# A change to a kernel

A Trainium2 kernel in raw Bass. Each change is traced through the code before it is run; then its result is given, and at the end why.

## The inputs

From the reference program:

~~~python
D_MODEL = 1024
BATCH = 1
SEQ = 512
DEPTH = 2
GRID_W = 64
CTX_LEN = 256
EPS = 1e-6
CONV_DIM = 512
CONV_WIDTH = 31
MLSTM_HEADS = 4
MLSTM_QK = 64
MLSTM_V = 128
MLSTM_CHUNK = 64
AB_SIZES = (CONV_DIM, CONV_DIM, MLSTM_HEADS * MLSTM_QK, MLSTM_HEADS * MLSTM_QK,
            MLSTM_HEADS * MLSTM_V, MLSTM_HEADS * MLSTM_V, 4 * MLSTM_HEADS)
AB_IN = sum(AB_SIZES)
AB_OUT = CONV_DIM + MLSTM_HEADS * MLSTM_V
MLA_HEADS = 16
MLA_Q_LORA = 512
MLA_KV_LORA = 256
MLA_NOPE = 64
MLA_ROPE = 32
MLA_V = 64
MLA_QK = MLA_NOPE + MLA_ROPE
MLA_IN = MLA_Q_LORA + MLA_KV_LORA + MLA_ROPE
ROPE_BASE = 10000.0
ATTN_BLOCK = 128
FFN_DIM = 2816
FFN_CONV_WIDTH = 3
DA_HEADS = 4
DA_HEAD_DIM = 64
DA_V_DIM = 2 * DA_HEAD_DIM
DA_QK = 2 * DA_HEADS * DA_HEAD_DIM
DA_WIDTH = DA_HEADS * DA_V_DIM
DIL_GROUPS = ((128, 1), (512, 4), (2048, 16))
DB_HEADS = 8
DB_HEAD_DIM = 64
DB_WIDTH = DB_HEADS * DB_HEAD_DIM
N_BRANCH = 2
FFN_HIDDEN = -(-8 * D_MODEL // (3 * 256)) * 256
Q_BLOCK = 128
def setup_inputs(seed=0):
    out = dict(first_inputs(seed))
    for name, value in second_inputs(seed + 1).items():
        if name != "x":
            out[name + "_2"] = value
    return out
def setup_inputs(seed=0):
    import zlib
    import numpy as np
    out = dict(_drawn_inputs(seed))
    spreads = {}
    factors = {'ab_ln_b': 4.162,
     'mla_q_norm': 8.0,
     'mla_q_gain': 8.0,
     'mla_k_gain': 8.0,
     'ffn_conv_b': 4.343}
    for name, (base, spread) in spreads.items():
        noise = np.random.default_rng([zlib.crc32(name.encode()), seed]).standard_normal(out[name].shape)
        drawn = base * np.exp(spread * noise) if base else spread * noise
        out[name] = jnp.asarray(drawn.astype(out[name].dtype))
    for name, factor in factors.items():
        out[name] = (out[name] * factor).astype(out[name].dtype)
    return out
~~~

## The kernel

This version passes the check below. Parts that the changes do not touch are left out, as marked.

~~~python
from contextlib import ExitStack
import concourse.bass as bass
import numpy as np
from concourse import mybir
F32 = mybir.dt.float32
F32R = mybir.dt.float32r
ACT = mybir.ActivationFunctionType
ALU = mybir.AluOpType
AX_X = mybir.AxisListType.X
P = 128
D = 1024
KD = D // P
T, C = 512, 256
TC = T + C
SLOTS = 3
# ... lines 16 to 21 left out
CT = 4
# ... lines 23 to 26 left out
LAYERS = 2
# ... lines 28 to 57 left out
G_QKVO = [_take(13), _take(13)]
G_ABOUT = [_take(KD), _take(KD)]
G_FFN = [_take(FFN_CHUNKS)]
G_MLA = [_take(7), _take(3)]
G_HEADS = _take(HEADS_A * 6 // KD)
G_MLAOUT = _take(KD)
G_FFN.append(_take(FFN_CHUNKS))
G_DIFF, G_DIL, G_MERGE, G_OUT = [], [], [], []
for _l in range(LAYERS):
    G_DIFF.append(_take(3 * HEADS_D))
    G_DIL.append(_take(9 * 4))
    G_MERGE.append(_take(3 * KD))
    G_OUT.append(_take(KD))
# ... lines 71 to 85 stand in the diff
CM = {n: i * P for i, n in enumerate(("ident", "ones", "upto", "from", "mask_f", "mask_b", "flip"))}
N_CM = len(CM) * P
NORMS = ["mix_lat", "mix_ctx", "ln_lat", "ln_ctx", "ffn_lat", "ffn_ctx", "mla_lat", "mla_ctx", "cq", "ckv_ctx", "ckv_lat", "mla_ffn"]
NORMS += [f"{w}{l}" for l in range(LAYERS) for w in ("mixpre", "mixpost", "ffnpre", "ffnpost")]
_k = {"ln_lat": CT, "ln_ctx": CT, "cq": 4, "ckv_ctx": 2, "ckv_lat": 2}
N_KT = [_k.get(n, KD) for n in NORMS]
N_BASE = [sum(N_KT[:i]) for i in range(len(NORMS))]
N_OUT = [sum(k for k, n in zip(N_KT[:i], NORMS) if "post" not in n) for i in range(len(NORMS))]
ARENA = 13300
def program(nc, stream, ada, xT, cT, cond, lam, pcol, cmat, trope, brope, bmask, out):
    with ExitStack() as ctx:
        def sb(name, shape, dt=F32):
            return ctx.enter_context(nc.sbuf_tensor(name, shape, dt))
        def sem(name):
            return ctx.enter_context(nc.semaphore(name))
        x = sb("x", [P, KD, T])
        xc = sb("xc", [P, KD, C])
        with nc.sbuf_tensor("under", [P, 4, KD * T], F32) as under:
# ... lines 104 to 108 left out
        pc = sb("pc", [P, N_PCOL])
        cm = sb("cm", [P, N_CM])
        mod = sb("mod", [P, LAYERS * ADA_M, 2])
# ... lines 112 to 116 left out
        cond_pad = sb("cond_pad", [P, KD, 32])
        lam_junk = sb("lam_junk", [P, 64])
        with nc.sbuf_tensor("arena", [P, ARENA], F32) as arena:
# ... lines 120 to 125 left out
        bank = [pB[:, 0:512], pB[:, 512:1024], pB2[:, :]]
        pS = ctx.enter_context(nc.psum_tensor("pS", [P, 1024], F32))
        pT = ctx.enter_context(nc.psum_tensor("pT", [P, 1024], F32))
        pO = ctx.enter_context(nc.psum_tensor("pO", [P, 512], F32))
# ... lines 130 to 143 left out
        lam_in = flat(attT)[:, 1024:1024 + LAYERS * 256]
        def col(name, i=0, parts=slice(0, P)):
            return pc[parts, _cols[name] + i:_cols[name] + i + 1]
        def dcol(name, i):
            return pc[:, bass.ds(v(i + _cols[name]), 1)]
        def modd(layer, part, kt, stream_):
            return mod[:, bass.ds(v(kt + (layer * ADA_M + part * KD)), 1), stream_:stream_ + 1].rearrange("p a b -> p (a b)")
        def modc(layer, part, kt, stream_):
            return mod[:, layer * ADA_M + part * KD + kt, stream_:stream_ + 1]
        def dyn(j, n, base=0):
            return bass.ds(v(j * n + base), n)
        ident, ones = cm[:, CM["ident"]:CM["ident"] + P], cm[:, CM["ones"]:CM["ones"] + P]
        def const(name, rows=P, cols=P):
            return cm[0:rows, CM[name]:CM[name] + cols]
        consts_in = sem("consts_in")
        rope_in = sem("rope_in")
        raw_full = [sem(f"raw_full{s}") for s in range(SLOTS)]
        hi_ready = sem("hi_ready")
        lo_ready = sem("lo_ready")
        chunk_done = sem("chunk_done")
# ... lines 164 to 170 stand in the diff
        nt_ready, nhi_ready, nlo_ready = sem("nt_ready"), sem("nhi_ready"), sem("nlo_ready")
        mean_sum, centred = sem("mean_sum"), sem("centred")
        conv_ready, gelu_ready, act_hi, act_lo = sem("conv_ready"), sem("gelu_ready"), sem("act_hi"), sem("act_lo")
        dve_step, act_step, dve_link = sem("dve_step"), sem("act_step"), sem("dve_link")
        gates_sum, gates_in, gates_log, logf_ready = sem("gates_sum"), sem("gates_in"), sem("gates_log"), sem("logf_ready")
        prefix_sum, u_ready = sem("prefix_sum"), sem("u_ready")
        guard_ready = sem("guard_ready")
        hs_sq, hs_scaled, hs_turned, hs_val, hs_hi, hs_lo = (sem("hs_sq"), sem("hs_scaled"), sem("hs_turned"), sem("hs_val"),
                                                             sem("hs_hi"), sem("hs_lo"))
        padded = sem("padded")
        s_ready, nm_ready, e_ready, pt_ready, ptc_act, ptc_dve, pv_ready, o_ready = (
            sem("s_ready"), sem("nm_ready"), sem("e_ready"), sem("pt_ready"), sem("ptc_act"), sem("ptc_dve"),
            sem("pv_ready"), sem("o_ready"))
# ... lines 184 to 213 left out
        def wt(s, kt, c0=0, c1=P):
            return w_hi[:, s, kt * P + c0:kt * P + c1], w_lo[:, s, kt * P + c0:kt * P + c1]
        def rows(hi, lo, width, kt, c0, c1, base=0):
# ... lines 217 to 223 left out
        def pe_first_chunks(pe, g, count, ready, src, width, n, kts=KD):
            for e in range(count):
                pe_wait_chunk(pe, g + e)
            for kt in range(kts):
                pe.wait_ge(*ready(kt))
                for e in range(count):
# ... lines 230 to 246 left out
        ctx_bank = [pT[:, 0:C], pT[:, 512:512 + C], pO[:, 0:C]]
        def act_square(act, name, kt, src, n, ready=None):
# ... lines 249 to 285 left out
        def dve_norm_tile(dve, name, kt, src, n, width, gain, shift, dst):
# ... lines 287 to 297 left out
            if kt >= 1:
# ... lines 299 to 304 left out
                else:
                    dve.scalar_tensor_tensor(lo, nt[:, k % 3, 0:n], shift(k), hi.bitcast(F32), ALU.add, ALU.subtract
                                             ).then_inc(nlo_ready, 1)
        def dve_norm(dve, name, src, n, width, gain, shift=None, dst=None):
            for kt in range(N_KT[NORMS.index(name)] + 1):
                dve_norm_tile(dve, name, kt, src, n, width, gain, shift, dst)
        def pe_square_sum(pe, name, kt, n):
            c = NORMS.index(name)
            if kt == 0 and c:
                pe.wait_ge(rt_ready, c)
            pe.wait_ge(sq_ready, N_BASE[c] + kt + 1)
            pe.matmul(pS[:, 0:n], ones, sq[:, kt % 2, 0:n], start=(kt == 0), stop=(kt == N_KT[c] - 1)).then_inc(sq_used, 1)
        def pe_norm(pe, name, n):
            for kt in range(N_KT[NORMS.index(name)]):
                pe_square_sum(pe, name, kt, n)
        def normed(name):
            return lambda kt: (nlo_ready, N_OUT[NORMS.index(name)] + kt + 1)
# ... lines 322 to 373 stand in the diff
        vm = view(6384, 6, HEADS_M * (V_M + 1))
        sig_o = view(9480, HEADS_M, TC)
        sq_junk = view(12552, 5 * P)
        vfeat = [flat(attA)[:, i * 512:i * 512 + 512] for i in range(2)]
        sig_g = [nt[:, i, :] for i in range(3)]
        grow = flat(attT)[0:40, 0:TC]
        prefix = [flat(attA)[0:56, 1024 + i * 192:1216 + i * 192] for i in range(2)]
        carry, carry_col = flat(attA)[0:1, 1408:1464], flat(attA)[0:56, 1464:1465]
        gt, ga = small[:, 128:224], small[:, 224:320]
        bcum, u_ = small[:, 320:368], small[:, 368:416]
        ncm, guard = small[:, 416:464], small[:, 464:512]
        cmx, cm_back, bplus = small[:, 128:176], small[:, 176:200], small[:, 224:272]
        den6, rden6, ss, rss = small[:, 44:50], small[:, 50:56], small[:, 56:62], small[:, 62:68]
# ... lines 387 to 411 left out
        qraw = [view(4096, T), under[:, 1, free + TC:free + TC + T]]
        kraw = [view(4608, TC), under[:, 1, free:free + TC]]
# ... lines 414 to 418 left out
        hsq = [under[:, 2, 0:T + TC], under[:, 0, free:free + T + TC]]
        hrt = under[:, 3, 0:T + TC]
# ... lines 421 to 425 left out
        def pe_out(pe, g0, src, width, n, kts=KD, ready=None):
# ... lines 427 to 445 left out
        def act_out(act, g0, made=2):
            items(act, KD + 2 - made, SLOTS, lambda m: act_hi_part(act, m + (g0 + made)))
        def dve_residual(dve, g0, m, dst, n, layer, part, stream_):
            dve.wait_ge(chunk_done, done(m + g0))
            dve.scalar_tensor_tensor(dst[:, m, :], bank[(m + g0) % SLOTS][:, 0:n], modc(layer, part, m, stream_), dst[:, m, :],
                                     ALU.mult, ALU.add).then_inc(evac[(m + g0) % SLOTS], 1)
# ... lines 452 to 517 left out
        def dve_joint_ffn(dve):
            for p, (j0, nj) in enumerate(PIECES):
# ... lines 520 to 522 left out
                def body(j):
# ... lines 524 to 528 left out
                    dve.tensor_scalar(cl, gpad[:, s, 1:1 + T], w[1], dcol("ffn_b", j), ALU.mult, ALU.add)
                    dve.tensor_scalar(cc, gpad_c[:, s, 1:1 + C], w[1], dcol("ffn_b", j), ALU.mult, ALU.add).then_inc(dve_step, 1)
                    dve.wait_ge(dve_step, v(j * 2 + 1))
                    dve.scalar_tensor_tensor(cl, gpad[:, s, 0:T], w[0], cl, ALU.mult, ALU.add)
                    dve.scalar_tensor_tensor(cc, gpad_c[:, s, 0:C], w[0], cc, ALU.mult, ALU.add).then_inc(dve_step, 1)
                    dve.wait_ge(dve_step, v(j * 2 + 2))
                    dve.scalar_tensor_tensor(cl, gpad[:, s, 2:2 + T], w[2], cl, ALU.mult, ALU.add)
                    dve.scalar_tensor_tensor(cc, gpad_c[:, s, 2:2 + C], w[2], cc, ALU.mult, ALU.add).then_inc(conv_ready, 1)
# ... lines 537 to 545 left out
                def out_body(m):
# ... lines 547 to 550 left out
                    dve.scalar_tensor_tensor(xm, bank[g % SLOTS][:, 0:T], modd(0, 5, m, 0), xm, ALU.mult, ALU.add)
                    dve.scalar_tensor_tensor(cm_, ctx_bank[g % SLOTS], modd(0, 5, m, 1), cm_, ALU.mult, ALU.add
# ... lines 553 to 598 left out
        def dve_ffn(dve, call, n, conv, layer, out_body):
            for p, (j0, nj) in enumerate(PIECES):
# ... lines 601 to 603 left out
                def body(j):
# ... lines 605 to 607 left out
                    if conv:
# ... lines 609 to 611 left out
                        dve.tensor_scalar(cj, gpad[:, s, 1:1 + n], w[1], dcol("ffn_b", j + layer * F_TILES), ALU.mult, ALU.add
                                          ).then_inc(dve_step, 1)
                        dve.wait_ge(dve_step, v(J * 2 + 1))
                        dve.scalar_tensor_tensor(cj, gpad[:, s, 0:n], w[0], cj, ALU.mult, ALU.add).then_inc(dve_step, 1)
                        dve.wait_ge(dve_step, v(J * 2 + 2))
                        dve.scalar_tensor_tensor(cj, gpad[:, s, 2:2 + n], w[2], cj, ALU.mult, ALU.add).then_inc(conv_ready, 1)
# ... lines 618 to 628 left out
        def residual_body(dve, dst, n, layer, stream_):
            def body(p, g0, m):
                dve.wait_ge(chunk_done, done(m + g0))
                xm = dst[:, dyn(m, 1), :].rearrange("p a b -> p (a b)")
                dve.scalar_tensor_tensor(xm, bank[(m + g0) % SLOTS][:, 0:n], modd(layer, 5, m, stream_), xm,
                                         ALU.mult, ALU.add).then_inc(evac[(m + g0) % SLOTS], 1)
            return body
        def f_body(dve):
            def body(p, g0, m):
# ... lines 638 to 641 left out
                else:
                    dve.tensor_tensor(fm, bank[(m + g0) % SLOTS][:, :], fm, ALU.add).then_inc(evac[(m + g0) % SLOTS], 1)
# ... lines 644 to 709 left out
        def dve_gates(dve, link):
# ... lines 711 to 738 left out
            dve.sem_inc(carried, 1)
# ... lines 740 to 748 left out
            dve.tensor_tensor(bplus, bcum, cmx, ALU.add).then_inc(bplus_ready, 1)
        NTOK = (T, C)
        CONVS = [(0, j) for j in range(CT)] + [(1, j) for j in range(CT)]
        diag = [under[:, j // 2, 2048 + j % 2 * TAPS * 32:2048 + (j % 2 + 1) * TAPS * 32] for j in range(CT)]
# ... lines 753 to 755 left out
        sq_ln = [under[:, 3, i * 512:i * 512 + 512] for i in range(2)]
        rt_ln, rstd_ln = under[:, 3, 1024:1536], under[:, 3, 1536:2048]
# ... lines 758 to 762 left out
        def dve_diag(dve):
            dve.tensor_reduce(stack, ident.rearrange("p (r m) -> p m r", m=32), AX_X, ALU.add).then_inc(stack_ready, 1)
            dve.wait_ge(stack_ready, 1)
            dve.wait_ge(chunk_done, done(G_QKVO[0] + 12))
            for j in range(CT):
                w = pc[:, _cols["conv_w"] + j * TAPS:_cols["conv_w"] + (j + 1) * TAPS]
                dve.tensor_tensor(diag[j].rearrange("p (k m) -> p k m", m=32), stack.unsqueeze(1).broadcast_to([P, TAPS, 32]),
                                  w.unsqueeze(2).broadcast_to([P, TAPS, 32]), ALU.mult).then_inc(diag_ready, 1)
        def pe_conv(pe, x):
            s, j = CONVS[x]
# ... lines 773 to 784 left out
        def pe_conv_sum(pe, x):
            s, j = CONVS[x]
# ... lines 787 to 794 left out
        def act_conv(act, x):
            n = NTOK[CONVS[x][0]]
# ... lines 797 to 802 left out
        def act_conv_out(act, x):
            s, j = CONVS[x]
            act.wait_ge(conv_sum, x + 1)
            act.activation(u_at(s)(j), pB[:, x % 2 * 512:x % 2 * 512 + NTOK[s]], ACT.Identity, bias=col("conv_b", j)).then_inc(conv_out, 1)
        def dve_conv(dve, x):
            n = NTOK[CONVS[x][0]]
# ... lines 809 to 850 left out
        def dve_ln_centre(dve, s):
            n = NTOK[s]
            dve.wait_ge(mean_sum, s + 1)
            for kt in range(CT):
                dve.scalar_tensor_tensor(u_at(s)(kt), bank[2][:, 0:n], -1.0 / (CT * P), u_at(s)(kt), ALU.mult, ALU.add).then_inc(centred, 1)
# ... lines 856 to 865 left out
        SCANS = 2 * HEADS_M
        STEPS = 6 * SCANS
# ... lines 868 to 870 left out
        expo = [flat(attT)[:, i * TC:(i + 1) * TC] for i in range(2)] + [under[:, 0, 1024:1024 + TC]]
        hflat = [under[:, 2, 0:TC], hsum[:, :, :].rearrange("p a b -> p (a b)")]
# ... lines 873 to 886 left out
        def pe_slot_free(pe, item):
            i = ITEMS.index(item) - 2
            if i < 0:
                pe.wait_ge(conv_ca, len(CONVS))
                pe.wait_ge(conv_cd, len(CONVS))
# ... lines 892 to 926 left out
        def pe_values_step(pe, m):
            q, kt = divmod(m, 6)
            d, h = q % 2, q // 2
            pe.wait_ge(ml_p, m + 1)
            if kt == 0:
                if q:
                    pe.wait_ge(ml_ev, q)
                else:
                    pe.wait_ge(conv_out, len(CONVS))
            began = set() if kt == 0 else {0, 1}
            for a, b in queries(d, kt):
                for t in range(a, b):
                    p = place(d, t)
                    last = pe.matmul(acc[:, p // 3, p % 3, :], expo[m % 3][:, t * P:(t + 1) * P], v_at(kt, h),
# ... lines 941 to 970 stand in the diff
            for i in range(10, 13):
                pe.wait_ge(*ev(G_QKVO[1] + i))
            pe.wait_ge(vm_copied, 2 * HEADS_M)
            for x in range(len(CONVS)):
# ... lines 975 to 980 stand in the diff
                    pe_ln_squares(pe, 0)
            pe_conv_sum(pe, len(CONVS) - 1)
            pe_item(pe, ("N", 0))
            pe_ln_mean(pe, 1)
            pe_item(pe, ("S", 0))
            pe_ln_squares(pe, 1)
            pe.wait_ge(rt_ready, NORMS.index("ln_ctx") + 1)
            at = ITEMS.index(("S", 0)) + 1
            for m in range(STEPS):
# ... lines 990 to 1004 stand in the diff
            for e in range(2):
                pe_wait_chunk(pe, g + e)
            for kt in range(KD):
                if kt == CT:
                    pe_item(pe, ("F", HEADS_M - 1))
                if kt < CT:
                    pe.wait_ge(nlo_ready, N_OUT[NORMS.index("ln_lat")] + kt + 1)
                else:
                    pe.wait_ge(hs_lo, 2 * (kt - CT) + 2)
                for e in range(2):
                    s = (g + e) % SLOTS
                    last = pe_three(pe, bank[s][:, 0:T], [(wt(s, kt), rows(*H, T, kt, 0, T))], kt == 0, kt == KD - 1)
                    if kt == KD - 1:
# ... lines 1018 to 1057 left out
        def act_mlstm(act):
            for x in range(len(CONVS)):
# ... lines 1060 to 1064 left out
            act_conv_out(act, len(CONVS) - 1)
            act.wait_ge(bplus_ready, 1)
            act.activation(guard, bplus, ACT.Exp, scale=-1.0).then_inc(guard_ready, 1)
            act_bias_rows(act, 0)
            act_ln_root(act, 1)
            act_ln_silu(act, 0)
            act_ln_silu(act, 1)
            act.preload_act_table_set(LN_EXP)
            for m in range(STEPS):
                q, kt = divmod(m, 6)
                act_weights(act, m)
                if kt == 2 and q % 2 == 0 and q:
                    act_head_sums(act, q // 2 - 1)
                if kt == 4 and q % 2 == 0 and q:
                    act_head_high(act, q // 2 - 1)
# ... lines 1080 to 1086 stand in the diff
            act.wait_ge(hs_lo, 2 * HEADS_M - 2)
            for kt in range(CT):
                act_ln_high(act, 1, kt, B, C)
            act_head_high(act, HEADS_M - 1)
        def link_on(s):
            count = [0]
            def link(eng, ins):
                count[0] += 1
                ins.then_inc(s, 1)
                eng.wait_ge(s, count[0])
            return link
        def dve_bias_diag(dve, q):
            dve.wait_ge(ml_nb, q + 1)
            dve.tensor_tensor(ndiag[q % 2].rearrange("p (a b) -> p a b", b=P), nbig[q % 2].rearrange("p (a b) -> p a b", b=P),
                              const("mask_b" if q % 2 == 0 else "mask_f").unsqueeze(1).broadcast_to([P, 6, P]), ALU.add).then_inc(ml_nd, 1)
# ... lines 1102 to 1109 left out
        def dve_scan_end(dve, link, q):
# ... lines 1111 to 1120 left out
            if d == 0:
                if h >= 2:
                    dve.wait_ge(hs_lo, 2 * (h - 1))
                dve.tensor_tensor(hflat[h % 2].rearrange("p (b t e) -> p b t e", b=2, e=P), acc[:, :, :, 0:V_M],
                                  r3.unsqueeze(3).broadcast_to([P, 2, 3, P]), ALU.mult).then_inc(ml_ev, 1)
            else:
                dve.wait_ge(ml_ev, q)
                for p, t in enumerate(ORDER[1]):
                    last = dve.scalar_tensor_tensor(hs[:, t, :], acc[:, p // 3, p % 3, 0:V_M], rden6[:, p:p + 1], hs[:, t, :], ALU.mult, ALU.add)
                last.then_inc(ml_ev, 1)
        def dve_head_scale(dve, h):
            hs = hflat[h % 2].rearrange("p (a b) -> p a b", b=P)
            dve.wait_ge(hs_sq, h + 1)
            dve.tensor_tensor(hs, hs, rss.unsqueeze(2).broadcast_to([P, 6, P]), ALU.mult).then_inc(hs_scaled, 1)
        def dve_head_value(dve, h):
            dve.wait_ge(hs_turned, h + 1)
            dve.scalar_tensor_tensor(hflat[h % 2], half_of("F", h)[:, 0:TC], col("head_gain", h), sig_o[:, h, :], ALU.mult, ALU.mult
                                     ).then_inc(hs_val, 1)
        def dve_head_low(dve, h):
            o = CT + h
            dve.wait_ge(hs_hi, 2 * h + 1)
            dve.tensor_tensor(h_lo[:, o * T:o * T + T], hflat[h % 2][:, C:TC], h_hi[:, o * T:o * T + T].bitcast(F32), ALU.subtract).then_inc(hs_lo, 1)
            dve.wait_ge(hs_hi, 2 * h + 2)
            dve.tensor_tensor(b_lo[:, o * C:o * C + C], hflat[h % 2][:, 0:C], b_hi[:, o * C:o * C + C].bitcast(F32), ALU.subtract).then_inc(hs_lo, 1)
# ... lines 1145 to 1150 stand in the diff
            dve_bias_diag(dve, 0)
            dve_ln_centre(dve, 1)
            dve_ln_scale(dve, 1)
            for m in range(STEPS):
                q, kt = divmod(m, 6)
                h = q // 2 - 1
                even = q % 2 == 0 and q
# ... lines 1158 to 1165 stand in the diff
                    dve_head_scale(dve, h)
                if kt == 4 and q + 1 < SCANS:
# ... lines 1168 to 1177 stand in the diff
            for kt in range(2, CT):
                dve_ln_low(dve, 0, kt, H, T)
            dve_head_value(dve, HEADS_M - 1)
            dve_head_low(dve, HEADS_M - 1)
            for kt in range(CT):
                dve_ln_low(dve, 1, kt, B, C)
        SRC = ((H, T), (B, C))
        def pe_glu(pe, s, first=0):
            items(pe, 2 * CT - first, SLOTS, lambda m: pe_chunk(pe, m + G_GLU[s], *SRC[s], NTOK[s]), first)
        def pe_qkvo(pe, s):
            src, width = SRC[s]
            for i in range(13):
                pe_chunk(pe, G_QKVO[s] + i, src, width, NTOK[s])
# ... lines 1191 to 1273 left out
        def pe_PV(pe, a, values, nv):
# ... lines 1275 to 1277 left out
            for k, val in enumerate(values):
                last = pe.matmul(pO[:, 0:nv], attT[:, a % 2, k * P:(k + 1) * P], val, start=(k == 0), stop=(k == len(values) - 1))
            last.then_inc(pv_ready, 1)
        def dve_M(dve, a, nk, scale, mask=None):
# ... lines 1282 to 1285 left out
            else:
                dve.sem_inc(scores_seen, 1)
                dve.wait_ge(e_ready, v(a + 1))
                dve.sem_inc(scores_seen, 1)
                dve.tensor_tensor_reduce(attA[:, q, 0:nk], score[q][:, 0:nk], mask, scale, -3e38, ALU.add, ALU.max,
# ... lines 1291 to 1318 left out
        HQ, HK, HC = (bank[0], pS[:, 0:512]), (bank[1], pS[:, 512:1024]), (bank[2][:, 0:C], pO[:, 0:C])
        def g_heads(i, c):
            return i * SLOTS + (G_HEADS + c)
        def pe_mla_heads(pe):
# ... lines 1323 to 1329 left out
            def body(i):
# ... lines 1331 to 1362 left out
                pe.sem_inc(chunk_done, 1)
# ... lines 1364 to 1437 left out
        def dve_mla_heads(dve):
# ... lines 1439 to 1446 left out
            dve.tensor_tensor(kr[r, C:TC], kr[r, C:TC], mt1[r, :], ALU.add).then_inc(kr_step, 1)
# ... lines 1448 to 1450 left out
            def raw(i, e):
# ... lines 1452 to 1465 left out
                dve.tensor_tensor(qr_[r, :], qr_[r, :], mt1[r, :], ALU.add).then_inc(hq_step, 1)
# ... lines 1467 to 1474 left out
            def body(i):
# ... lines 1476 to 1484 left out
                for step, k in unit_steps(UA):
# ... lines 1486 to 1491 left out
                    elif step == "O":
                        t = k % TB
                        dve_O(dve, a0 + k, lambda a, r: dve.tensor_scalar(o_all[:, t, dyn(n, 64)], pO[:, e % 2 * 64:e % 2 * 64 + 64], r, None, ALU.mult
# ... lines 1495 to 1647 left out
        def pe_weighted(pe, l, u, t):
# ... lines 1649 to 1663 left out
            if diff(u):
                for b in range(TB):
                    o = t % 2 * T + b * P
                    last = pe.matmul(pO[:, 0:P], at[:, o:o + P], vals[:, 0, b, :], start=(b == 0), stop=(b == TB - 1))
            else:
                for c in range(2):
                    for b in range(2):
                        o = c * T + b * P
                        pe.matmul(pO[:, halves(c)], at[:, o:o + P], vals[:, 0, (t + b) % TB, halves(c)], start=(b == 0), stop=False)
                    for gi in (1, 2):
                        for j in range(4):
                            o = c * T + (gi + 1) * P + 32 * j
                            last = pe.matmul(pO[32 * j:32 * j + 32, halves(c)], at[:, o:o + 32], vals[:, gi, j, halves(c)],
                                             start=False, stop=(gi == 2))
            last.then_inc(pair_v, 1)
        def pe_finish(pe, l, u):
# ... lines 1680 to 1683 left out
            for t in range(TB):
                last = pe.transpose(pO[:, t * P:(t + 1) * P], od[u % 2][:, t, :], ident)
# ... lines 1686 to 1774 left out
        def act_finish(act, l, u):
# ... lines 1776 to 1778 left out
            else:
                act.wait_ge(o_turned, KD + l * TURNS + u + 1)
                act.activation(b_hi[:, slot(u) * T:(slot(u) + 1) * T], pO[:, :], ACT.Copy).then_inc(o_hi, 1)
# ... lines 1782 to 1816 left out
        def dve_rope(dve, link, l, k):
# ... lines 1818 to 1828 left out
            if windowed:
                a, b = (m.rearrange("p (q j h i) -> p h q j i", q=TB, j=4, h=2) for m in (knat, qsw[r % 2]))
                win = dst.rearrange("p (q h j i) -> p h q j i", q=TB, j=4, h=2)
                dve.tensor_tensor(win[:, 1], a[:, 0], b[:, 0], ALU.add)
                dve.tensor_tensor(win[:, 0, 1:TB], a[:, 1, 0:TB - 1], b[:, 1, 0:TB - 1], ALU.add)
                dve.tensor_tensor(win[:, 0, 0], a[:, 1, TB - 1], b[:, 1, TB - 1], ALU.add).then_inc(rope_done, 1)
            else:
                dve.tensor_tensor(dst, dst, qsw[r % 2], ALU.add).then_inc(rope_done, 1)
        def dve_maxima(dve, link, l, u, t):
# ... lines 1838 to 1843 left out
            else:
                dve.sem_inc(scores_seen, 1)
                dve.wait_ge(pair_e, n)
                dve.sem_inc(scores_seen, 1)
                for c in range(2):
                    last = dve.tensor_tensor_reduce(flat(attA)[:, each(c)], pS[:, each(c)], masks[:, t, :], 64 ** -0.5, -3e38,
                                                    ALU.add, ALU.max, mx[:, o + c:o + c + 1])
                link(dve, last)
                dve.tensor_scalar(nm[:, o:o + 2], mx[:, o:o + 2], -1.0, None, ALU.mult).then_inc(pair_m, 1)
        def dve_combine(dve, link, l, u, t):
# ... lines 1854 to 1860 left out
            dve.scalar_tensor_tensor(e_[:, each(0)], e_[:, each(1)], ratio, e_[:, each(0)], ALU.mult, ALU.add).then_inc(pair_c, 1)
# ... lines 1862 to 1866 left out
        def dve_outputs(dve, link, l, u, t):
# ... lines 1868 to 1874 left out
            if diff(u):
                dve.tensor_scalar(od[u % 2][:, t, :], pO[:, 0:P], rsum[:, o:o + 1], None, ALU.mult).then_inc(pair_o, 1)
            else:
                dve.tensor_tensor(od[u % 2][:, t, :].rearrange("p (a b) -> p a b", a=2), pO[:, 0:P].rearrange("p (a b) -> p a b", a=2),
                                  rsum[:, o:o + 2].unsqueeze(2).broadcast_to([P, 2, 64]), ALU.mult).then_inc(pair_o, 1)
        def dve_scale(dve, l, u):
            F = diff_no(l, u)
            dve.wait_ge(o_sq, F * 3 + 3)
            dve.tensor_tensor(od[u % 2], od[u % 2], orss.unsqueeze(2).broadcast_to([P, TB, P]), ALU.mult).then_inc(o_scaled, 1)
        def dve_value(dve, l, u):
            dve.wait_ge(o_turned, KD + l * TURNS + u + 1)
            if diff(u):
                dve.tensor_scalar(of, pO[:, :], col("subln", l), 1.0 - lambda_init(l), ALU.mult, ALU.mult).then_inc(o_val, 1)
        def dve_finish(dve, l, u):
            dve.wait_ge(o_hi, KD + l * TURNS + u + 1)
            o = slice(slot(u) * T, (slot(u) + 1) * T)
            dve.tensor_tensor(b_lo[:, o], of if diff(u) else pO[:, :], b_hi[:, o].bitcast(F32), ALU.subtract).then_inc(o_lo, 1)
# ... lines 1892 to 1931 left out
        def second(m):
            return pS[:, 0:T] if m == KD - 1 else pO[:, :]
# ... lines 1934 to 1969 left out
        def dve_merge(dve, l):
            for m in range(KD):
# ... lines 1972 to 1983 left out
                dve.tensor_tensor(f[:, m, :], tm[:, 0, :], tm[:, 1, :], ALU.add).then_inc(merged, 1)
# ... lines 1985 to 1997 left out
        def dve_post(dve, name, l, gain, before):
            c = NORMS.index(name)
            dve.wait_ge(rstd_ready, c + 1)
            for kt in range(KD + 1):
# ... lines 2002 to 2006 left out
                if kt >= 1:
                    k = kt - 1
                    dve.wait_ge(nt_ready, N_BASE[c] + k + 1)
                    dve.tensor_tensor(x[:, k, :], x[:, k, :], nt[:, k % 3, :], ALU.add).then_inc(x_ready, 1)
# ... lines 2011 to 2017 left out
        def _(sp):
            for dst, src in ((pc[:, :], pcol), (cm[:, :], cmat), (x[:, :, :], xT), (xc[:, :, :], cT),
# ... lines 2020 to 2026 left out
            for k in range(ADA_FIRST):
                sp.dma_start(ada_place(k), ada[k]).then_inc(ada_first[k], 16)
# ... lines 2029 to 2032 left out
            for s in range(SLOTS):
                sp.dma_start(spare[s], ada[ADA_FIRST + s]).then_inc(ada_in[s], 16)
            turns = (n_ada - ADA_FIRST) // SLOTS
            with sp.Fori(1, turns) as r:
                for s in range(SLOTS):
                    sp.wait_ge(ada_used, r * SLOTS + (ADA_FIRST + s - SLOTS + 1))
                    sp.dma_start(spare[s], ada[r * SLOTS + (ADA_FIRST + s)]).then_inc(ada_in[s], 16)
            for k in range(ADA_FIRST + turns * SLOTS, n_ada):
                s = (k - ADA_FIRST) % SLOTS
                sp.wait_ge(ada_used, k - SLOTS + 1)
                sp.dma_start(spare[s], ada[k]).then_inc(ada_in[s], 16)
# ... lines 2044 to 2049 left out
            for kt in range(KD):
                sp.wait_ge(x_ready, (2 * LAYERS - 1) * KD + kt + 1)
# ... lines 2052 to 2057 left out
                pool.tensor_tensor(w_lo[:, s, :], w_raw[:, s, :], w_hi[:, s, :].bitcast(F32), ALU.subtract
                                   ).then_inc(lo_ready, 1)
            with pool.Fori(0, G_ALL // SLOTS) as r:
                for s in range(SLOTS):
                    lo_part(r * SLOTS + s, s)
            for g in range(G_ALL // SLOTS * SLOTS, G_ALL):
                lo_part(g, g % SLOTS)
        @block.tensor
        def _(pe):
            pe.sem_inc(chunk_done, SLOTS)
            pe.sem_inc(pt_ready, 2)
            pe.sem_inc(pv_ready, CR)
            pe.wait_ge(consts_in, 96)
            pe.wait_ge(silu_done, 1)
# ... lines 2072 to 2080 stand in the diff
            pe.wait_ge(nlo_ready, norm_done("mix_ctx"))
            pe_glu(pe, 1)
            pe_qkvo(pe, 0)
            pe_qkvo(pe, 1)
            pe_mlstm(pe)
            pe_about(pe)
            pe.wait_ge(hs_lo, 2 * HEADS_M)
            pe.wait_ge(nlo_ready, norm_done("ln_ctx"))
            pe_out_sums(pe, G_ABOUT[1], B, C, C, KD, None, "ffn_ctx")
            pe_joint_ffn(pe)
            pe_mla_in(pe)
            pe_norm(pe, "cq", T)
            pe_norm(pe, "ckv_ctx", C)
            pe_norm(pe, "ckv_lat", T)
# ... lines 2095 to 2097 left out
            for l in range(LAYERS):
# ... lines 2099 to 2105 left out
        def _(act):
            act.sem_inc(ptc_act, 1)
            act.sem_inc(e_ready, 2)
            act.wait_ge(consts_in, 96)
            act.wait_ge(cond_zero, 1)
            act.activation(cond_pad[:, :, 0:2], cond_sb[:, :].rearrange("p (a b) -> p a b", b=2), ACT.Silu).then_inc(silu_done, 1)
# ... lines 2112 to 2151 left out
            act.wait_ge(lam_sums, 2 * LAYERS)
            act.activation(lam_s, lam_s, ACT.Exp).then_inc(lam_exp, 1)
            ft = tile_of(f)
            for l in range(LAYERS):
# ... lines 2156 to 2168 left out
        def _(dve):
            for b in range(SLOTS):
                dve.sem_inc(evac[b], 1)
            dve.sem_inc(conv_ready, SLOTS)
            dve.sem_inc(act_lo, SLOTS)
            dve.sem_inc(ptc_dve, 1)
            dve.sem_inc(o_ready, 2)
            dve.sem_inc(hq_ready, 1)
            dve.sem_inc(hq_step, 1)
            link = link_on(dve_link)
            dve.memset(cond_pad[:, :, :], 0.0).then_inc(cond_zero, 1)
            dve.wait_ge(consts_in, 96)
            for l in range(LAYERS):
                for e in range(2):
                    o = l * 256 + e * 128
# ... lines 2184 to 2192 stand in the diff
            dve.memset(vm.rearrange("p a (h e) -> p (a h) e", e=V_M + 1)[:, :, V_M:V_M + 1], 1.0).then_inc(padded, 1)
            dve.wait_ge(padded, 1)
            xt, xct = tile_of(x), tile_of(xc, C)
            def mods(l, part, s):
                return lambda kt: modc(l, part, kt, s)
            def pad_gates(n, count):
                dve.memset(gpad[:, :, 0:1], 0.0)
                dve.memset(gpad[:, :, n + 1:n + 2], 0.0).then_inc(padded, 1)
                dve.wait_ge(padded, count)
            dve_norm(dve, "mix_lat", xt, T, T, mods(0, 1, 0), mods(0, 0, 0), (*H, 0))
            dve_norm(dve, "mix_ctx", xct, C, C, mods(0, 1, 1), mods(0, 0, 1), (*B, 0))
            dve_glu(dve, 0)
            dve_glu(dve, 1)
# ... lines 2206 to 2231 left out
            for l in range(LAYERS):
# ... lines 2233 to 2236 left out
            for l in range(LAYERS):
# ... lines 2238 to 2244 left out
                dve_post(dve, f"ffnpost{l}", l, "ffn_post", 2 * l + 1)
def chunk(w, cols=P):
    k, n = w.shape
    c = np.zeros((P, KD, P), w.dtype)
    c[:, :k // P, :n] = w.reshape(k // P, P, n).transpose(1, 0, 2)
    return c.reshape(P, KD * P)
# ... lines 2251 to 2263 left out
def weight_stream(a):
# ... lines 2265 to 2283 left out
    for h0 in range(0, HEADS_A, 4):
        for h in (h0, h0 + 2):
            pair = np.zeros((P, KD, P), uq.dtype)
            for e in range(2):
                pair[:, e * 4:e * 4 + 4] = uq[:, (h + e) * QK_A + WITH_PARTNERS].reshape(4, P, P).transpose(1, 0, 2)
            out.append(pair.reshape(P, KD * P))
        out.append(np.concatenate([ukv[:, h * P:(h + 1) * P].reshape(2, P, P).transpose(1, 0, 2) for h in range(h0, h0 + 4)], 1
                                  ).reshape(P, KD * P))
    out += columns(a["mla_w_out"][0])
    out += ffn_chunks(a["ffn_w_in"][1], a["ffn_w_out"][1])
    for l in range(LAYERS):
# ... lines 2295 to 2305 left out
                out += gate(m + 2)
        out += columns(a["w_out_2"][l])
        out += ffn_chunks(a["w_gate_up_2"][l], a["w_down_2"][l])
    assert len(out) == G_ALL
    return np.stack(out)
def feature_columns(a):
    p = np.zeros((P, N_PCOL), np.float32)
    def put(name, w):
        p[:, _cols[name]:_cols[name] + w.shape[1]] = w
    def cols_of(w):
        return w.reshape(-1, P).T
    put("ada_b", cols_of(a["ada_b"]))
    put("conv_w", a["ab_conv_w"][0].reshape(TAPS, CT, P).transpose(2, 1, 0).reshape(P, CT * TAPS))
# ... lines 2319 to 2326 stand in the diff
    put("ffn_b", cols_of(a["ffn_conv_b"]))
    p[0:8, _cols["gate_row"]], p[32:40, _cols["gate_row"]] = a["ab_gate_bias"][0][:8], a["ab_gate_bias"][0][8:]
    for n, k in (("mix_pre", "norm_mix_pre_2"), ("mix_post", "norm_mix_post_2"), ("ffn_pre", "norm_ffn_pre_2"), ("ffn_post", "norm_ffn_post_2"),
                 ("subln", "subln_g_2")):
        put(n, cols_of(a[k]))
    return p
def shape_constants():
    i = np.arange(P)
    cm = np.zeros((P, N_CM), np.float32)
    def put(name, m):
        cm[:m.shape[0], CM[name]:CM[name] + m.shape[1]] = m
    put("ident", np.eye(P))
    put("ones", np.ones((P, P)))
# ... lines 2340 to 2350 left out
    tok = np.arange(T).reshape(TB, P // 4, 4).transpose(0, 2, 1).reshape(T)
# ... lines 2352 to 2355 left out
    by_tile = tok.reshape(TB, 4, 2, P // 8)
    half = [by_tile[h // 2, :, h % 2, :].reshape(-1) for h in range(2 * TB)]
    window = [np.concatenate([half[2 * j - 1], half[2 * j]]) for j in range(TB)]
    mask = np.full((P, TB, T), NEG, np.float32)
    for j in range(TB):
        q = tok[j * P:(j + 1) * P]
        near = np.tile(np.concatenate([window[j], window[(j + 1) % TB]]), (P, 1))
        own = np.stack([tok[tok % 4 == t % 4] for t in q])
        keys_ = np.concatenate([near, own, own], 1)
        dil = np.repeat(np.array(GROUPS), [2 * P, P, P])
        gap = q[:, None] - keys_
        mask[:, j, :] = np.where((gap % dil == 0) & (np.abs(gap) <= SIDE * dil), 0.0, NEG)
    return cm, trope, brope, mask, tok
def kernel(**inputs):
    import concourse.bacc as bacc
    from concourse.bass_utils import run_bass_kernel_spmd
# ... lines 2372 to 2378 stand in the diff
        "xT": tiles_of(a["x"][0]),
        "cT": tiles_of(a["ctx"][0]),
        "cond": np.stack([a["c"][0].reshape(KD, P).T, a["c_ctx"].reshape(KD, P).T], 2).reshape(P, 2 * KD),
        "lam": np.ascontiguousarray(np.broadcast_to(a["lam_2"].reshape(1, -1), (P, LAYERS * 256))),
        "pcol": feature_columns(a),
        "cmat": cm, "trope": trope, "brope": brope, "bmask": mask,
    }
    nc = bacc.Bacc("TRN2", target_bir_lowering=False, num_devices=1)
    d = {k: nc.dram_tensor(k, w.shape, F32, kind="ExternalInput").ap() for k, w in arrays.items()}
    out = nc.dram_tensor("out", (P, KD, T), F32, kind="ExternalOutput").ap()
    program(nc, d["stream"], d["ada"], d["xT"], d["cT"], d["cond"], d["lam"], d["pcol"], d["cmat"], d["trope"], d["brope"],
            d["bmask"], out)
    got = run_bass_kernel_spmd(nc, [arrays], core_ids=[0]).results[0]["out"]
    y = np.empty((T, D), got.dtype)
    y[tok] = got.transpose(2, 1, 0).reshape(T, D)
    return y[None]
~~~

## The check

Each version is built for the chip and then run in the instruction-level simulator with its race detector on. The run must end, and the outputs must be finite and agree with the reference within bounds. A version can fail by a data race, a semaphore race, a deadlock, NaN or inf, wrong values, a read of memory that it has not written, or a refusal by the build. The simulator fills memory that was never written with NaN and refuses most reads of bytes that still belong to an earlier tile.

## Change 1, to the kernel above

~~~diff
--- before.py
+++ after.py
@@ -71,15 +71,15 @@
     G_FFN.append(_take(FFN_CHUNKS))
 G_ALL = _at
 ADA_M = 6 * KD
-ADA_G = 4
-ADA_FIRST = 2 * 2 * KD // ADA_G
+ADA_G = 16
+ADA_FIRST = KD
 _cols = {}
 _nc = 0
 for _name, _n in (("ada_b", LAYERS * ADA_M), ("conv_w", CT * TAPS), ("conv_b", CT), ("ln_g", CT), ("ln_b", CT),
                   ("head_gain", HEADS_M), ("q_norm", 4), ("kv_norm", 2), ("q_gain", 1), ("k_gain", 1),
                   ("ffn_w", LAYERS * 3 * F_TILES), ("ffn_b", LAYERS * F_TILES), ("gate_row", 1),
                   ("mix_pre", LAYERS * KD), ("mix_post", LAYERS * KD), ("ffn_pre", LAYERS * KD),
-                  ("ffn_post", LAYERS * KD), ("subln", LAYERS), ("pick", 2)):
+                  ("ffn_post", LAYERS * KD), ("subln", LAYERS)):
     _cols[_name] = _nc
     _nc += _n
 N_PCOL = _nc
@@ -164,7 +164,7 @@
         evac = [sem(f"evac{b}") for b in range(SLOTS)]
         ada_first = [sem(f"ada_first{k}") for k in range(ADA_FIRST)]
         ada_in = [sem(f"ada_in{s}") for s in range(SLOTS)]
-        ada_used, ada_row, ada_turned = sem("ada_used"), sem("ada_row"), sem("ada_turned")
+        ada_used, ada_turned = sem("ada_used"), sem("ada_turned")
         silu_done, cond_zero = sem("silu_done"), sem("cond_zero")
         mod_ready = sem("mod_ready")
         sq_ready, sq_used, rt_ready, rstd_ready = sem("sq_ready"), sem("sq_used"), sem("rt_ready"), sem("rstd_ready")
@@ -322,52 +322,44 @@
         def norm_done(name):
             c = NORMS.index(name)
             return N_OUT[c] + N_KT[c]
-        n_ada = LAYERS * ADA_M // ADA_G * 2
+        n_ada = LAYERS * ADA_M // ADA_G * KD
         half = KD * T // 2
         spare = [under[:, 1, 0:half], under[:, 2, half:], under[:, 3, half:]]
-        row = [under[:, 0, i * 512:i * 512 + 512] for i in range(2)]
-        pick = pc[:, _cols["pick"]:_cols["pick"] + 2]
+        turned = under[:, 0, 0:512]
+        ada_bank = [bank[0], pO[:, :], pO[:, :], bank[2], pO[:, :], bank[2]]
+        ADA_BANK_FREE = (0, 0, 2, 0, 3, 4)
         def ada_place(k):
             if k < ADA_FIRST:
                 return view(k * half, half) if k < 6 else spare[k - 5]
             return spare[(k - ADA_FIRST) % SLOTS]
         def pe_ada(pe, k):
-            g = k // 2
+            g, kt = k // KD, k % KD
             if k < ADA_FIRST:
                 pe.wait_ge(ada_first[k], 16)
             else:
                 pe.wait_ge(ada_in[(k - ADA_FIRST) % SLOTS], ((k - ADA_FIRST) // SLOTS + 1) * 16)
-            if k % 2 == 0 and g >= 2:
-                pe.wait_ge(ada_row, g - 1)
-            for e in range(KD // 2):
-                last = pe.matmul(bank[g % 2][32 * e:32 * e + 32, :], cond_pad[:, k % 2 * (KD // 2) + e, :],
-                                 ada_place(k)[:, e * 512:e * 512 + 512], start=(k % 2 == 0), stop=(k % 2 == 1))
+            if kt == 0 and ADA_BANK_FREE[g]:
+                pe.wait_ge(ada_turned, ADA_BANK_FREE[g])
+            for e in range(4):
+                last = pe.matmul(ada_bank[g][32 * e:32 * e + 32, :], cond_pad[:, kt, :],
+                                 ada_place(k)[:, e * 512:e * 512 + 512], start=(kt == 0), stop=(kt == KD - 1))
             last.then_inc(ada_used, 1)
-        def pe_ada_turn(pe, g):
-            pe.wait_ge(ada_row, g + 1)
-            for e in range(ADA_G):
-                o = 2 * (g * ADA_G + e)
-                last = pe.matmul(bank[2][:, o:o + 2], row[g % 2][:, e * P:(e + 1) * P], pick, start=True, stop=True)
-            last.then_inc(ada_turned, 1)
-        def dve_ada(dve, g):
-            dve.wait_ge(ada_used, 2 * g + 2)
-            if g >= 2:
-                dve.wait_ge(ada_turned, g - 1)
-            dve.tensor_copy(row[g % 2], bank[g % 2]).then_inc(ada_row, 1)
-        def dve_mod(dve, link, g0, g1, count, turned):
-            m0, m1 = g0 * ADA_G, g1 * ADA_G
-            dve.wait_ge(ada_turned, g1)
-            link(dve, dve.tensor_tensor(mod[:, m0:m1, :], turned[:, 2 * m0:2 * m1].rearrange("p (a b) -> p a b", b=2),
-                                        pc[:, _cols["ada_b"] + m0:_cols["ada_b"] + m1].unsqueeze(2).broadcast_to([P, m1 - m0, 2]),
-                                        ALU.add))
+        def dve_mod(dve, link, g):
+            m0, m1 = g * ADA_G, (g + 1) * ADA_G
+            dve.wait_ge(ada_used, (g + 1) * KD)
+            dve.transpose(turned, ada_bank[g]).then_inc(ada_turned, 1)
+            dve.wait_ge(ada_turned, g + 1)
+            last = dve.tensor_tensor(mod[:, m0:m1, :], turned.rearrange("p (a b) -> p a b", b=32)[:, :, 0:2],
+                                     pc[:, _cols["ada_b"] + m0:_cols["ada_b"] + m1].unsqueeze(2).broadcast_to([P, m1 - m0, 2]),
+                                     ALU.add)
+            link(dve, last)
             for l in range(LAYERS):
                 for part in (1, 4):
                     o = l * ADA_M + part * KD
                     if m0 <= o < m1:
                         mp = mod[:, o:o + KD, :]
-                        last = dve.tensor_scalar(mp, mp, 1.0, None, ALU.add)
-            last.then_inc(mod_ready, 1)
-            dve.wait_ge(mod_ready, count)
+                        link(dve, dve.tensor_scalar(mp, mp, 1.0, None, ALU.add))
+            dve.sem_inc(mod_ready, 1)
         PADW = (TAPS - 1) // 2
         up = [view(0, CT, T + 2 * PADW), view(2168, CT, C + 2 * PADW)]
         qm, km = view(3312, 2, TC), view(4848, 2, TC)
@@ -941,30 +933,14 @@
                                      start=(p // 3 not in began), stop=((kt, t) == last_into(d, p // 3)))
                     began.add(p // 3)
             last.then_inc(ml_pv, 1)
-        ADA_N = n_ada - ADA_FIRST
-        def ada_step(k):
-            return (k - ADA_FIRST) * STEPS // ADA_N
-        def ada_groups_at(m):
-            return [g for g in range(ADA_FIRST // 2, n_ada // 2) if ada_step(2 * g + 1) == m]
-        def pe_ada_late(pe, k):
-            g = k // 2
-            pe.wait_ge(ada_in[(k - ADA_FIRST) % SLOTS], ((k - ADA_FIRST) // SLOTS + 1) * 16)
-            if k % 2 == 0 and k > ADA_FIRST:
-                pe.wait_ge(ada_row, g)
-            for e in range(KD // 2):
-                last = pe.matmul(bank[2][32 * e:32 * e + 32, :], cond_pad[:, k % 2 * (KD // 2) + e, :],
-                                 ada_place(k)[:, e * 512:e * 512 + 512], start=(k % 2 == 0), stop=(k % 2 == 1))
-            last.then_inc(ada_used, 1)
-        def pe_ada_turn_late(pe, g):
-            pe.wait_ge(ada_row, g + 1)
-            for e in range(ADA_G):
-                o = 2 * (g * ADA_G + e)
-                last = pe.matmul(pO[:, o:o + 2], row[g % 2][:, e * P:(e + 1) * P], pick, start=True, stop=True)
-            last.then_inc(ada_turned, 1)
-        def dve_ada_late(dve, g):
-            dve.wait_ge(ada_used, 2 * g + 2)
-            dve.wait_ge(ada_turned, g - 1)
-            dve.tensor_copy(row[g % 2], bank[2]).then_inc(ada_row, 1)
+        ADA_CONV = 15
+        def ada_in_conv(x):
+            k = ADA_FIRST + (x if x < KD else x - 1)
+            return [] if x == KD or x > ADA_CONV else [k]
+        def ada_in_scan(m):
+            if m == 0:
+                return [ADA_FIRST + ADA_CONV]
+            return [ADA_FIRST + ADA_CONV + 1 + m // 2] if m % 2 and ADA_FIRST + ADA_CONV + 1 + m // 2 < n_ada else []
         def pe_mlstm(pe):
             pe.wait_ge(padded, 1)
             pe.wait_ge(ncm_ready, 1)
@@ -975,6 +951,8 @@
                 pe_conv(pe, x)
                 if x:
                     pe_conv_sum(pe, x - 1)
+                for k in ada_in_conv(x):
+                    pe_ada(pe, k)
                 if x == CT + 1:
                     pe_ln_mean(pe, 0)
                 if x == CT + 3:
@@ -990,15 +968,9 @@
                 while m + 1 < STEPS and at <= ITEMS.index(("S", m + 1)):
                     pe_item(pe, ITEMS[at])
                     at += 1
-                for k in range(ADA_FIRST, n_ada):
-                    if ada_step(k) == m:
-                        pe_ada_late(pe, k)
-                for g in ada_groups_at(m - 2):
-                    pe_ada_turn_late(pe, g)
+                for k in ada_in_scan(m):
+                    pe_ada(pe, k)
                 pe_values_step(pe, m)
-            for m in (STEPS, STEPS + 1):
-                for g in ada_groups_at(m - 2):
-                    pe_ada_turn_late(pe, g)
         def pe_about(pe):
             g = G_ABOUT[0]
             pe.wait_ge(ml_ev, SCANS)
@@ -1080,7 +1052,7 @@
                 if kt == 5 and q + 1 < SCANS:
                     act_bias_rows(act, q + 1)
             act.wait_ge(ml_pv, STEPS)
-            act.wait_ge(ada_turned, n_ada // 2)
+            act.wait_ge(mod_ready, n_ada // KD)
             for kt in range(CT):
                 act_ln_high(act, 0, kt, H, T)
             act_head_sums(act, HEADS_M - 1)
@@ -1145,6 +1117,8 @@
         def dve_mlstm(dve, link):
             for x in range(len(CONVS)):
                 dve_conv(dve, x)
+                if x == KD:
+                    dve_mod(dve, link, 1)
                 if x == CT + 2:
                     dve_ln_centre(dve, 0)
             dve_ln_scale(dve, 0)
@@ -1158,8 +1132,9 @@
                 if kt == 3 and even:
                     dve_head_value(dve, h)
                 dve_weighted(dve, m)
-                for g in ada_groups_at(m - 1):
-                    dve_ada_late(dve, g)
+                for g in range(2, n_ada // KD):
+                    if m and g * KD + KD - 1 in ada_in_scan(m - 1):
+                        dve_mod(dve, link, g)
                 if kt == 0 and q:
                     dve_scan_end(dve, link, q - 1)
                 if kt == 2 and even:
@@ -1168,10 +1143,8 @@
                     dve_bias_diag(dve, q + 1)
                 if kt == 5 and even:
                     dve_head_low(dve, h)
-            for g in ada_groups_at(STEPS - 1):
-                dve_ada_late(dve, g)
             dve_scan_end(dve, link, SCANS - 1)
-            dve_mod(dve, link, ADA_FIRST // 2, n_ada // 2, 2, pO)
+            dve_mod(dve, link, n_ada // KD - 1)
             for kt in range(2):
                 dve_ln_low(dve, 0, kt, H, T)
             dve_head_scale(dve, HEADS_M - 1)
@@ -2072,9 +2045,6 @@
             pe_norm(pe, "mix_lat", T)
             for k in range(ADA_FIRST):
                 pe_ada(pe, k)
-                if k % 2 and k > 1:
-                    pe_ada_turn(pe, k // 2 - 1)
-            pe_ada_turn(pe, ADA_FIRST // 2 - 1)
             pe_first_chunks(pe, G_GLU[0], 2, normed("mix_lat"), H, T, T)
             pe_norm(pe, "mix_ctx", C)
             pe_glu(pe, 0, 2)
@@ -2184,9 +2154,7 @@
                     dve.tensor_tensor_reduce(lam_junk[:, :], lam_in[:, o:o + 64], lam_in[:, o + 64:o + 128], 1.0, 0.0, ALU.mult, ALU.add,
                                              lam_s[:, 2 * l + e:2 * l + e + 1]).then_inc(lam_sums, 1)
                     dve.wait_ge(lam_sums, 2 * l + e + 1)
-            for g in range(ADA_FIRST // 2):
-                dve_ada(dve, g)
-            dve_mod(dve, link, 0, ADA_FIRST // 2, 1, bank[2])
+            dve_mod(dve, link, 0)
             for s in range(2):
                 dve.memset(up[s][:, :, 0:PADW], 0.0)
                 dve.memset(up[s][:, :, PADW + NTOK[s]:2 * PADW + NTOK[s]], 0.0)
@@ -2319,8 +2287,6 @@
     for n, k in (("conv_b", "ab_conv_b"), ("ln_g", "ab_ln_g"), ("ln_b", "ab_ln_b"), ("head_gain", "ab_head_gain"),
                  ("q_norm", "mla_q_norm"), ("kv_norm", "mla_kv_norm")):
         put(n, cols_of(a[k][0]))
-    for e in range(KD // 2):
-        p[32 * e, _cols["pick"]] = p[32 * e + 1, _cols["pick"] + 1] = 1.0
     p[:, _cols["q_gain"]] = a["mla_q_gain"][0][WITH_PARTNERS]
     p[:, _cols["k_gain"]] = a["mla_k_gain"][0][WITH_PARTNERS]
     put("ffn_w", a["ffn_conv_w"].reshape(LAYERS * 3 * F_TILES, P).T)
@@ -2372,7 +2338,7 @@
     a = {k: np.asarray(w) for k, w in inputs.items()}
     cm, trope, brope, mask, tok = shape_constants()
     tiles_of = lambda m: np.ascontiguousarray(m.T.reshape(-1, P, m.shape[0]).transpose(1, 0, 2))
-    ada = a["ada_w"].reshape(LAYERS, 2, KD // 2, P, ADA_M // ADA_G, ADA_G * P).transpose(0, 4, 1, 3, 2, 5).reshape(-1, P, KD // 2 * ADA_G * P)
+    ada = a["ada_w"].reshape(LAYERS, KD, P, ADA_M // ADA_G, ADA_G, 4, 32).transpose(0, 3, 1, 2, 5, 4, 6).reshape(-1, P, ADA_G * P)
     arrays = {
         "stream": weight_stream(a),
         "ada": np.ascontiguousarray(ada),
~~~

### Trace

1. Hunks in order.
- Constants: `ADA_G` 4 to 16, `ADA_FIRST` from 2·2·8/4 = 8 to `KD` = 8; column "pick" dropped.
- Semaphores: `ada_row` removed.
- Ada block: `n_ada` = 96/16·8 = 48; `row` and `pick` replaced by `turned` = under[:, 0, 0:512]; `ada_bank`, `ADA_BANK_FREE`; `pe_ada` accumulates 8 chunks per group; `dve_mod` transposes a PSUM bank on VectorE; `mod_ready` now counts groups.
- Late helpers replaced by `ADA_CONV`, `ada_in_conv`, `ada_in_scan`.
- `pe_mlstm`: chunks issued inside the conv loop and the scan loop.
- `act_mlstm`: wait on `mod_ready` ≥ 6 instead of `ada_turned`.
- `dve_mlstm`: `dve_mod` calls at `x == KD`, in the scan, and at the end.
- PE and DVE start: turns removed, `dve_mod(dve, link, 0)`.
- Host: "pick" data removed, `ada` laid out anew.

2. Does the new host layout match the kernel? `ada_w` is reshaped to (2, 8, 128, 3, 16, 4, 32), and 3·16·4·32 = 6144 = 6·1024. The transpose gives (layer, group, kt, P, e, a, b), so row k = g·8 + kt holds columns e·512 + a·32 + b for feature a·128 + e·32 + b. `pe_ada` takes `g, kt = k // KD, k % KD` and slices `e * 512:e * 512 + 512`, writing partitions 32e to 32e+31. Output row 32e + r is condition r. Transposing each 32×32 block gives turned[32e + b, a·32 + r], and `[:, :, 0:2]` selects r = 0, 1. That is feature p = 32e + b of tile m0 + a, as `mod` wants. The layout is right.

3. Is the transpose legal? The Trainium skill's VectorE page gives that engine a transpose in 32×32 blocks, and its PSUM page lets VectorE read PSUM. The input is fp32 [128, 512], one bank, and the output lies in SBUF. The one-quadrant outputs with `start=(kt == 0)` clear only their own bank × quadrant, so four open groups e = 0..3 in one bank do not disturb each other. Nothing objectionable here.

4. First group: chunks k = 0..7 go to `bank[0]`, no bank wait since `ADA_BANK_FREE[0]` is 0. `ada_used` reaches 8. DVE waits `(0 + 1) * KD` = 8, transposes, waits `ada_turned` ≥ 1, adds the bias through `link`, then `tensor_scalar` on part 1 (o = 8 lies in 0..15) through `link`. Each DVE result is waited for. PE's next use of bank 0 in `pe_first_chunks` waits on `ready(kt)`, i.e. `nlo_ready` of mix_lat. The printed `dve_norm` that produces it follows `dve_mod(0)` on DVE, so the bank is read before it is rewritten.

5. Which chunks does PE issue in the conv loop? `CONVS = [(0, j) for j in range(CT)] + [(1, j) for j in range(CT)]` with `CT = 4` has 8 entries, and the loop is `for x in range(len(CONVS))`, x = 0..7.
- x = 0: k = 8 + 0 = 8.
- x = 4: k = 12.
- x = 7: k = 15.

`ada_in_conv` makes provision for x = 8 (empty) and x = 9..15 (k = 16..22), because `ADA_CONV = 15`. Does the loop reach those values? It ends at x = 7. Are k = 16..22 issued somewhere else?

6. Scan loop: `ada_in_scan(0)` returns [8 + 15] = [23]. For odd m it returns 24 + m // 2: m = 1 gives 24, m = 3 gives 25, m = 47 gives 47. `STEPS` is 6·2·`HEADS_M`; with the reference's four heads it is 48. The smallest chunk in the scan is 23. Thus the printed calls issue 8..15 and then 23 onward; chunks 16 to 22 are issued by no printed call. The intended total 8 + 15 + 1 + 24 = 48 holds only for a conv loop of at least 16 trips.

7. What does SP do meanwhile? The loop `with sp.Fori(1, turns) as r` waits `ada_used` ≥ r·3 + 6 + s before loading k = r·3 + 8 + s.
- r = 1: k = 11, 12, 13 need 9, 10, 11.
- r = 2: k = 14, 15, 16 need 12, 13, 14.
- r = 3: k = 17 needs 15, k = 18 needs 16, k = 19 needs 17.

After PE's k = 15, `ada_used` is 8 + 8 = 16. SP therefore loads 17 and 18 and blocks at k = 19.

8. PE at m = 0 calls `pe_ada(pe, 23)`. The wait is on `ada_in[(23 - 8) % 3]` = `ada_in[0]` for (15 // 3 + 1)·16 = 96. Slot 0 receives k = 8, 11, 14, 17, which is 64. The next load of slot 0 is k = 20, behind the blocked k = 19. `ada_used` rises only by `last.then_inc(ada_used, 1)` in `pe_ada`, which PE cannot reach. SP waits for 17 and PE waits for 96, each for the other. The data could not rescue it: outside SP's own loads and `pe_ada`, no printed line increments either semaphore.

9. DVE side: `if x == KD: dve_mod(dve, link, 1)` in a loop over x = 0..7 is never true, so group 1 is never transposed either. `ada_turned` would have stopped at 1, while `ADA_BANK_FREE[2]` asks for 2. This is a second missing link of the same origin. DVE's later groups wait on `ada_used` ≥ 24, also never met.

10. Other banks: group 1 lands in `pO` during the conv. The lines of `pe_conv`, `pe_conv_sum` and the gates that could use `pO` are left out, so a conflict there cannot be shown. `bank[2]` is read by `dve_ln_centre`; with k = 24 onward its bank change lies beyond the stop at k = 23. `turned` at under[:, 0, 0:512] stays clear of `diag` (2048 and up) and `expo[2]` (1024 to 1791). No competitor for the verdict appears among the printed lines.

11. Removed blocks: `ada_row` loses both its increments and its waits among the printed lines, and the old `pick` matmuls go with their buffer. ScalarE's new wait `mod_ready` ≥ 6 would need all six `dve_mod` calls, of which g = 1 is missing; it comes after the stop in step 8.

12. Weighing: the startup, layout and transpose are sound. The conv loop has 8 trips while the chunk schedule and the group 1 transpose assume at least 16. The PE/SP cycle at chunk 23 against chunk 19 is certain on every schedule and comes before any output. A race on `pO` in left-out lines is possible but unshown. The forecast is a hang.

Verdict before the run: it deadlocks (chance of passing: 3 in 100).

### Result

The version deadlocked.

~~~text
DeadlockException: Deadlock detected!
simulate(): machine quiescent with 27 timeline(s) still parked — deadlock:
  core 0 I-16330: parked on SemWait { wait: SyncWait { sync_type: semaphore, id: 215, ant_name: Some("ml_pv"), wait_mode: sem_ge_imm, wait_value: Some(1), wait_reg: None }, receive_overhead_ns: 8 }
  core 0 I-21459: parked on SemWait { wait: SyncWait { sync_type: semaphore, id: 122, ant_name: Some("ada_used"), wait_mode: sem_ge_imm, wait_value: Some(24), wait_reg: None }, receive_overhead_ns: 7 }
  core 0 I-221: parked on SemWait { wait: SyncWait { sync_type: semaphore, id: 105, ant_name: Some("hi_ready"), wait_mode: sem_ge_reg, wait_value: None, wait_reg: Some("Pool_tmp_218") }, receive_overhead_ns: 35 }
  core 0 I-2524: parked on SemWait { wait: SyncWait { sync_type: semaphore, id: 119, ant_name: Some("ada_in0"), wait_mode: sem_ge_imm, wait_value: Some(96), wait_reg: None }, receive_overhead_ns: 29 }
[cut]
~~~

## Trying a fix

Steps 5 to 9 of the trace found this fault: `ada_in0` at 96 is the wait for chunk 23, and `ada_used` at 24 is `dve_mod` of group 2. Chunks 16 to 22 need issuing, and group 1 needs its transpose; both belong in the schedule helpers and the scan loop.

~~~diff
--- before.py
+++ after.py
@@ -934,12 +934,12 @@
                     began.add(p // 3)
             last.then_inc(ml_pv, 1)
-        ADA_CONV = 15
+        ADA_CONV = KD - 1
         def ada_in_conv(x):
-            k = ADA_FIRST + (x if x < KD else x - 1)
-            return [] if x == KD or x > ADA_CONV else [k]
+            return [ADA_FIRST + x] if x < ADA_CONV else []
         def ada_in_scan(m):
+            k0 = ADA_FIRST + ADA_CONV
             if m == 0:
-                return [ADA_FIRST + ADA_CONV]
-            return [ADA_FIRST + ADA_CONV + 1 + m // 2] if m % 2 and ADA_FIRST + ADA_CONV + 1 + m // 2 < n_ada else []
+                return [k0]
+            return [k for k in range(k0 + 1, n_ada) if 1 + (k - k0 - 1) * 3 // 2 == m]
         def pe_mlstm(pe):
             pe.wait_ge(padded, 1)
@@ -1118,6 +1118,4 @@
             for x in range(len(CONVS)):
                 dve_conv(dve, x)
-                if x == KD:
-                    dve_mod(dve, link, 1)
                 if x == CT + 2:
                     dve_ln_centre(dve, 0)
@@ -1133,5 +1131,5 @@
                     dve_head_value(dve, h)
                 dve_weighted(dve, m)
-                for g in range(2, n_ada // KD):
+                for g in range(1, n_ada // KD):
                     if m and g * KD + KD - 1 in ada_in_scan(m - 1):
                         dve_mod(dve, link, g)
~~~

Chunks 8 to 14 go in the conv loop, 15 at m = 0, and 16 to 47 at steps 1 to 47, so all 48 are issued in order. `dve_mod` runs for groups 1 to 4 at m = 1, 12, 24 and 36, and for group 5 after the scan. At m = 1 PE waits for a transpose that needs only chunk 15. The main risk is a left-out user of `pO` while group 1 is open across the conv; the failing run reported none. Chance of passing: 77 in 100.

The patched version passed the check.

The run confirms that issuing all 48 chunks in SP's load order, together with making group 1's transpose reachable, ends the deadlock; the patched version was not run on a chip. The patch cures the fault. It leaves 7 chunks in the conv loop, moves chunk 15 from the last conv trip to step 0 of the scan, issues 16 to 22 there as well, respaces the later chunks, and moves group 1's transpose into the scan. "needs only chunk 15" is too narrow: on DVE `dve_weighted(dve, 1)` also precedes that transpose. Calling `dve_mod(dve, link, 1)` right after DVE's conv loop would at least need PE to issue chunk 15 before `pe_ln_squares(pe, 1)`, for example back in PE's conv loop. With the patch's schedule the call would stand before `dve_ln_centre(dve, 1)`, while PE issues chunk 15 only after `pe_ln_squares(pe, 1)` and its wait on `rt_ready` for `ln_ctx`; judging by the names, since the bodies are left out, that wait depends on the centring, which would be a new deadlock. No run tried it. No run tested a hunk alone.

## Why change 1 failed

The rule comes from the code: SP reloads a slot only on the count of chunks that PE has used, so PE must issue every chunk once, in SP's load order. Before the change, `for k in range(ADA_FIRST, n_ada)` with `ada_step(k) == m` gave each late chunk one step of the scan, whatever the conv loop's length. A chip would hang too, since by the code these waits cannot be met; not run there.

The trace in hindsight. Steps 5 to 8 decided it and hold. Step 12's 16 trips hold for the chunk schedule alone: `if x == KD` needs only nine. Step 9's second fault is real but masked by the first; in the patched version the scan loop's range begins at group 1, so its transpose is reached at m = 1. Step 10's doubt over `pO` rested on left-out code: the failing run does not settle it, while the patched version passed with group 1 open in `pO` from the first conv trip to m = 0. The value of `HEADS_M` in step 6 was taken from the reference; the definition is left out.

To carry over. When work fed through a ring of slots is spread over the trips of existing loops, list which item each real trip issues, check that every item appears once and in load order, and check that each `x ==` guard lies inside the loop's range.
